# A change to a kernel

A Trainium2 kernel in raw Bass. Each change is traced through the code before it is run; then its result is given, and at the end why.

## The inputs

From the reference program:

~~~python
D_MODEL = 1024
BATCH = 1
SEQ = 256
DEPTH = 2
N_A_LAYERS = DEPTH // 2
N_B_LAYERS = DEPTH - N_A_LAYERS
D_RNN = D_MODEL
LRU_BLOCKS = 4
LRU_BLOCK_W = D_RNN // LRU_BLOCKS
CONV_W = 4
LRU_C = 8.0
N_HEADS = 8
HEAD_DIM = D_MODEL // N_HEADS
ROT_DIM = HEAD_DIM // 4
ROPE_THETA = 500000.0
MOBA_BLOCK = 256
MOBA_TOPK = 3
Q_CHUNK = 64
N_EXPERTS = 64
N_GROUPS = 8
TOPK_GROUPS = 4
TOPK_EXPERTS = 8
D_EXPERT = 256
D_SHARED = 256
ROUTED_SCALE = 2.5
MOE_ROW_BLOCK = 256
PLE_DIM = 256
DN_ALPHA = (2 * DEPTH) ** 0.25
DN_BETA = (8 * DEPTH) ** -0.25
LN_EPS = 1e-5
kernel_name = 'yoco_rglru_moba_moe_deepnorm'
~~~

The reference program's inputs, by name, type and shape:

~~~text
x: float32 [1, 256, 1024]
p: float32 [2, 1, 256, 256]
ln_g: float32 [2, 2, 1024]
ln_b: float32 [2, 2, 1024]
a_w_in: float32 [1, 1024, 2048]
a_b_in: float32 [1, 2048]
a_conv_w: float32 [1, 4, 1024]
a_conv_b: float32 [1, 1024]
a_gate_a_w: float32 [1, 4, 256, 256]
a_gate_a_b: float32 [1, 4, 256]
a_gate_i_w: float32 [1, 4, 256, 256]
a_gate_i_b: float32 [1, 4, 256]
a_lambda: float32 [1, 1024]
a_w_out: float32 [1, 1024, 1024]
kv_ln_g: float32 [1024]
kv_ln_b: float32 [1024]
w_kv: float32 [1024, 2048]
b_w_q: float32 [1, 1024, 1024]
b_w_o: float32 [1, 1024, 1024]
router_w: float32 [2, 1024, 64]
router_b: float32 [2, 64]
exp_w_gate: float32 [2, 64, 1024, 256]
exp_w_up: float32 [2, 64, 1024, 256]
exp_w_down: float32 [2, 64, 256, 1024]
sh_w_gate: float32 [2, 1024, 256]
sh_w_up: float32 [2, 1024, 256]
sh_w_down: float32 [2, 256, 1024]
ple_w: float32 [2, 256, 1024]
ple_gate_w: float32 [2, 1024, 1024]
~~~

## The kernel

This version passes the check below. Parts that the changes do not touch are left out, as marked.

~~~python
from contextlib import ExitStack
import numpy as np
import concourse.bass as bass
from concourse import mybir
F32 = mybir.dt.float32
F32R = mybir.dt.float32r
BF16 = mybir.dt.bfloat16
I32 = mybir.dt.int32
ALU = mybir.AluOpType
ACT = mybir.ActivationFunctionType
AX_X = mybir.AxisListType.X
P = 128
D = 1024
KC = D // P
T = 256
TC = T // P
HALF = 512
NH, DH = 8, 128
ROT = DH // 4
HR = ROT // 2
NE, NG, EPG = 64, 8, 8
TOPG, TOPE = 4, 8
# ... lines 23 to 32 left out
CAP = 64
NJ = T // CAP
OVER = 32
NCOL = NJ * NE + 1
NOBLK = NJ * NE
# ... lines 38 to 70 left out
SLOT_OF, FREED_BY = ring()
SEVEN = ("mix0", "pg0", "keys0", "query0", "mix1", "pg1")
SUM_ORDER = {"mix": ("t1", "t2", "s1", "s2", "s4", "s3", "t3", "e", "t4"),
# ... lines 74 to 80 stand in the diff
TABLE = 4 + OVER + 8
# ... lines 82 to 87 stand in the diff
R2_SIZE = 12 * P + 8 * ROT
GU = KC * 2 * DE
C_ID, C_IOTA, C_ROPE = 0, P, P + CAP
C_QM = C_ROPE + TC * 2 * ROT
C_LT = C_QM + (NJ - 1) * NE
C_KK = C_LT + NG * NG
C_S1 = C_KK + 8
C_KEY = C_S1 + 1
C_MAP = C_KEY + NE
C_OFF = C_MAP + 2 * NE
C_CM = C_OFF + NJ * NE
C_AI = C_CM + 4
C_N = C_AI + P
V_BIN, V_CW, V_CB, V_GA, V_GI, V_LAM, V_KG, V_KB, V_N = 0, 16, 48, 56, 64, 72, 80, 88, 96
def build(nc, xt_d, x_d, pt_d, cst_d, cstb_d, chan_d, rows_d, tab_d, win_d, gates_d, wout_d, shared_d,
          router_d, experts_d, ple_d, pgate_d, wkv_d, wq_d, wo_d, out_d):
    ctx = ExitStack()
    with ctx:
        def sb(name, shape, dt=F32):
            return ctx.enter_context(nc.sbuf_tensor(name, shape, dt))
# ... lines 108 to 122 left out
        cst = sb("cst", [P, C_N])
# ... lines 124 to 126 left out
        ident_b, upper_b, ones_b, causal_b = (bconst[:, i, :] for i in range(4))
# ... lines 128 to 152 left out
        oh = cut_split("onehot", [P, TC, 2 * P])
# ... lines 154 to 166 left out
        score, choice, cm, mrep, selm, w8 = (rt[:, i] for i in range(6))
        cmp2 = rt[:, 6:8]
        gtmp = sb("gtmp", [P, TC, 3, NG])
        sorting = sb("sorting", [P, 3 * NE])
        below, place = sorting[:, 0:NE], sorting[:, NE:3 * NE]
        m8 = place.rearrange("p (c g e) -> p c g e", c=TC, g=NG)
        top8 = sb("top8", [P, TC, 8])
        wsum = sb("wsum", [P, TC, 2])
        selb = sb("selb", [P, TC, 2, NE], BF16)
        spare = ptk[:, :, :].rearrange("p k t -> p (k t)")
        ovr = spare[:, 0:2 * (NJ - 1) * NE].rearrange("p (a n) -> p a n", a=2)
# ... lines 178 to 184 stand in the diff
        kT, vt, hkT = R[:, 0], R[:, 1].rearrange("p k t -> p (k t)").rearrange("p (c n) -> p c n", c=TC), R[:, 2]
        qT = sq
        mixed = R[:, 1].rearrange("p k t -> p (k t)").rearrange("p (c n) -> p c n", c=TC)
        oT = xT
        tokm = z
# ... lines 190 to 198 left out
        PS = ctx.enter_context(nc.psum_tensor("ps", [P, 8, HALF], F32))
# ... lines 200 to 209 left out
        def S(name):
            if name not in names:
                names[name] = sem(name)
            return names[name]
# ... lines 214 to 259 left out
        MIX = 7
# ... lines 261 to 263 left out
        for stage in SEVEN:
# ... lines 265 to 274 left out
        GATE_BANK = {"A": 0, "B": 2, "C": 1, "D": 3}
# ... lines 276 to 279 left out
        KQ_BANK = {"keys0": {"A": 0, "C": 1, "B": 2, "D": 3, "last": 2}, "query0": {"A": 4, "C": 5, "B": 6, "D": 7, "last": 6}}
# ... lines 281 to 283 left out
        KQ_JOINT = {"keys0": joint, "query0": flat[:, 3 * D:3 * D + HALF]}
        def kq_lhs(stage, c, j):
            return {"keys0": hkT, "query0": xT}[stage][:, 4 * j:4 * j + 4, own(c)]
        def kq_weight(stage, j, h):
            u, w = (loaded_at[f"{KQ_NAME[stage]}{2 * j + i}"][0] for i in range(2))
            return W[:, u:w + 1:w - u, :].rearrange("p u (k n) -> p u k n", k=2)[:, :, :, half(h)]
# ... lines 290 to 297 left out
        def half(h):
            return slice(h * HALF, h * HALF + HALF)
        def own(c):
            return slice(c * P, c * P + P)
        def link(eng, s, counter, ins):
            counter[0] += 1
            ins.then_inc(s, 1)
# ... lines 305 to 307 left out
        def _(sp):
            def load(name, src):
                sp.dma_start(unit(name), src).then_inc(unit_sem[loaded_at[name][0]], 16)
            def gate_up(L, p, src):
                sp.dma_start(E(SLOT_OF[p])[:, 0:GU], src[:, 0:GU]).then_inc(S(f"gu{p // 2 % 4}_loaded_{L}"), 16)
            def gate_up_part(L, p, src, part, k0, k1):
                ks = slice(k0 * 2 * DE, k1 * 2 * DE)
                sp.dma_start(E(SLOT_OF[p])[:, ks], src[:, ks]).then_inc(S(f"{GATE_UP[part]}{p // 2 % 4}_loaded_{L}"), 16)
            def down(L, p, src):
                sp.dma_start(E(SLOT_OF[p])[:, GU:EXPERT], src[:, GU:EXPERT]).then_inc(S(f"down{p // 2 % 4}_loaded_{L}"), 16)
# ... lines 318 to 337 left out
            sp.dma_start(cst[:, :], cst_d).then_inc(small, 16)
# ... lines 339 to 346 left out
            sp.wait_ge(S("sums"), sums_at["mix0", "t2"])
            sp.wait_ge(S("mix_mm"), 2)
# ... lines 349 to 409 left out
            sp.wait_ge(S("mix_mm"), MIX)
# ... lines 411 to 430 left out
            sp.wait_ge(S("sums"), sums_at["pg0", "t4"])
# ... lines 432 to 434 left out
            sp.wait_ge(S("k_mm"), 3)
            sp.wait_ge(S("sums"), sums_at["keys0", "t2"])
            for i in range(4):
                load(f"wo{i}", wo_d[i])
            sp.wait_ge(S("k_mm"), KQ)
            sp.wait_ge(S("q_mm"), 4)
            sp.wait_ge(S("sums"), sums_at["query0", "t4"])
# ... lines 442 to 451 left out
            sp.wait_ge(S("mix_mm"), 2 * MIX)
# ... lines 453 to 460 left out
        def _(pe):
            def mm(out, lhsT, rhs, first, last, shared_bank=False):
                return nc.tensor.matmul(out, lhsT, rhs, start=first, stop=last, skip_group_check=shared_bank)
            def bank(b, n=HALF):
                return PS[:, b, 0:n]
            pe.wait_ge(S("pads0"), 1)
# ... lines 467 to 513 left out
            def product(L, b, lhs, weight):
                for k in range(4):
                    m = mm(bank(b), lhs[:, k, :], weight[:, k, :], k == 0, k == 3)
                m.then_inc(S("mix_mm"), 1)
            def mix(L):
                A, C, B, E = (mix_bank(L, c, h) for c in range(TC) for h in range(2))
# ... lines 520 to 529 left out
                pe.wait_ge(S("first_out"), FIRST_OUT[f"mix{L}"])
                for k in range(4):
                    m = mm(bank(A), mix_lhs(L, 0, 1)[:, k, :], mix_weight(L, 1, 0)[:, k, :], False, k == 3, True)
                m.then_inc(S("mix_mm"), 1)
                pe.wait_ge(S("sums"), sums_at[f"mix{L}", "e"])
                for k in range(4):
                    m = mm(bank(C), SUM[3][:, k, :], mix_weight(L, 1, 1)[:, k, :], False, k == 3, True)
                m.then_inc(S("mix_mm"), 1)
                pe.wait_ge(S("sums"), sums_at[f"mix{L}", "t3"])
                product(L, E, SUM[2], mix_weight(L, 0, 1))
            def last_mix(L, i):
                if i == 0:
                    pe.wait_ge(S("sums"), sums_at[f"mix{L}", "t4"])
# ... lines 543 to 549 stand in the diff
                        pe.wait_ge(S(ready), count + j)
                    for k in range(4):
                        m = nc.tensor.transpose(PS[:, b + j, k * P:k * P + P],
                                                src[:, c, (4 * j + k) * P:(4 * j + k + 1) * P], ident)
                    m.then_inc(S(done), 1)
            def ple(L, c, h):
                for k in range(2):
                    m = mm(bank(4 + 2 * c + h), ptk[:, k, own(c)], kmajor(f"ple_{L}")[:, k, half(h)], k == 0, k == 1)
# ... lines 558 to 565 stand in the diff
                    mm(bank(2 * c + h), cst[:, C_AI:C_AI + P], x_res[:, c, half(h)], True, False, True)
                def sort():
                    pe.wait_ge(S("placed"), L + 1)
                    pe.wait_ge(S("rank_t_out"), L + 1)
                    for j in range(2):
                        mm(PS[:, 7, j * P:j * P + P], mwT[:, j * P:j * P + P], place, True, True)
                    mm(PS[:, 7, 2 * P:2 * P + NE], crep, place[:, 0:NE], True, True)
                    mm(PS[0:1, 7, 2 * P + NE:3 * P], cst[:, C_CM + 3:C_CM + 4], place[:, 0:NE], True, True
                       ).then_inc(S("sorted_mm"), 1)
                def gather(q, bank_no):
                    for kk in range(2):
                        k = 2 * q + kk
                        for j, part in enumerate((x_hi, x_lo)):
                            for c in range(TC):
                                m = mm(PS[:, bank_no, kk * 2 * P:(kk + 1) * 2 * P], part[:, c, k * P:k * P + P],
                                       oh[:, c, :], j == 0 and c == 0, j == 1 and c == TC - 1)
                    m.then_inc(S(f"gather_mm_{L}"), 1)
                def first_gather():
                    banks = (6, 5, 7)
                    def part(q, x, c, first):
                        for kk in range(2):
                            k = 2 * q + kk
# ... lines 588 to 595 stand in the diff
                        part(q, x_lo, 0, False)
# ... lines 597 to 603 stand in the diff
                        for h in range(2):
                            mm(bank(2 * c + h), ohT[:, own(c)], part[:, half(h)], False, False, True)
                def last_scatter(c, h):
                    mm(bank(2 * c + h), ohT[:, own(c)], y_hi[:, half(h)], False, False, True)
                    mm(bank(2 * c + h), ohT[:, own(c)], y_lo[:, half(h)], False, True, True).then_inc(S(f"summed_{L}"), 1)
# ... lines 609 to 619 left out
                residual(1, 0)
                for _ in range(3):
                    mm(bank(7), cst[:, C_AI:C_AI + P], x_res[:, 1, half(1)], True, True)
# ... lines 623 to 630 stand in the diff
                    m = mm(PS[:, 4, 2 * P:3 * P], selb[:, cc, :, :].rearrange("p a e -> p (a e)"), ones_b,
# ... lines 632 to 638 stand in the diff
                    pe.wait_ge(S(f"turned_{L}"), 4)
                    mm(PS[0:1, 7, 0:OVER], ovs[0:OVER, 0:1], ident[0:OVER, 0:OVER], True, True
                       ).then_inc(S("over_mm"), 1)
                def expert_group(g, it, b, slots, loads, first=False, own_gather=False, next_gather=False,
                                 shared=False, rests=(), rest_at=KC // 2, by_pairs=False):
                    rows = P // len(slots)
                    if own_gather:
                        pe.wait_ge(S(f"onehot_{L}"), it + 1)
# ... lines 647 to 685 left out
                    if next_gather:
                        pe.wait_ge(S(f"onehot_{L}"), it + 2)
# ... lines 688 to 752 left out
            def after(L):
# ... lines 754 to 775 left out
                pe.wait_ge(S("xT_out"), 12 * L + 4 + 2)
# ... lines 777 to 782 left out
                pe.wait_ge(S("first_out"), FIRST_OUT[stage])
# ... lines 784 to 786 left out
                pe.wait_ge(S("xT_out"), 12 * L + 4 + 4)
                pe.wait_ge(S("sums"), sums_at[stage, "s2"])
                product("B", GSUM[1], gate_sum(1))
                pe.wait_ge(S("first_out"), FIRST_OUT[stage] + 1)
# ... lines 791 to 809 left out
            def heads(c, b, count):
                pe.wait_ge(S("rope"), count)
                turn(tokm, c, b, "heads_mm")
            def kq_product(stage, b, lhs, weight, first=True):
# ... lines 814 to 830 stand in the diff
                pe.wait_ge(S("sums"), sums_at[stage, "s3"])
                kq_product(stage, "D", GSUM[2], kq_weight(stage, 0, 1))
            def kq_last(stage):
                pe.wait_ge(S("sums"), sums_at[stage, "t4"])
                kq_product(stage, "last", kq_lhs(stage, 1, 1), kq_weight(stage, 0, 0))
# ... lines 836 to 844 stand in the diff
            turn(x_res, 1, 2, "xT_mm")
            for i in range(4):
# ... lines 847 to 853 stand in the diff
            kq_last("keys0")
            kq_second("query0")
            heads(1, 2, 4)
            middle_products("query0")
            heads(0, 4, 6)
            kq_last("query0")
            def values_in(h, c, ks):
                project(hkT, "wv", c, h, 2 * h + c, "v_mm", ks)
            def head_scores(h):
# ... lines 863 to 868 left out
                mm(PS[:, b, 2 * P:3 * P], ident_b, causal_b, False, True, True).then_inc(S("score_mm"), 1)
# ... lines 870 to 929 left out
        def _(act):
            def a(out, in_, f, **kw):
                return nc.scalar.activation(out, in_, f, **kw)
# ... lines 933 to 935 left out
            def load_norm(n):
                act.dma_start(lnp[:, :, :], rows_d[2 * n * D:2 * (n + 1) * D].rearrange("(a l e) -> a l e", a=1, l=2)
                              .broadcast_to([P, 2, D])).then_inc(S("norm_loaded"), 16)
# ... lines 939 to 949 left out
            act.dma_start(rb[:, :, :], rows_d[8 * D:8 * D + LAYERS * NE].rearrange("(a l e) -> a l e", a=1, l=LAYERS)
                          .broadcast_to([P, LAYERS, NE])).then_inc(small, 16)
# ... lines 952 to 974 left out
            def copy_xT(n, c, b):
                for j in range(2):
                    act.wait_ge(S("xT_mm"), 4 * n + 2 * c + j + 1)
                    a(xT[:, 4 * j:4 * j + 4, own(c)], PS[:, b + j, :].rearrange("p (k s) -> p k s", k=4), ACT.Copy
                      ).then_inc(S("xT_out"), 1)
            def first_product(L):
                act.wait_ge(S("mix_mm"), MIX * L + 1)
                a(joint, PS[:, mix_bank(L, 0, 0), :], ACT.Copy).then_inc(S("first_out"), 1)
            def moe(L):
                def rounded(c):
                    act.wait_ge(S("x1_out"), 4 * L + 2 * c + 2)
                    if c == 0 and L == 0:
                        act.wait_ge(S("mix_mm"), MIX)
                    a(x_hi[:, c, :], x_res[:, c, :], ACT.Copy).then_inc(S("x_hi"), 1)
# ... lines 989 to 1008 left out
                a(mwT, PS[:, 4, 0:2 * P], ACT.Copy).then_inc(S("rank_t_out"), 1)
# ... lines 1010 to 1036 left out
            def first_gate_product(L):
                act.wait_ge(S("pgate_mm"), GATE * L + 1)
                a(joint, PS[:, GATE_BANK["A"], :], ACT.Copy).then_inc(S("first_out"), 1)
            def fifth_gate_product(L):
                act.wait_ge(S("pgate_mm"), GATE * L + 3)
                a(z[:, 1, half(1)], PS[:, GATE_BANK["C"], :], ACT.Copy).then_inc(S("first_out"), 1)
            def gate(L, n):
                c, at, w = OUT_PIECES[n]
                if n == 0:
                    act.wait_ge(S("pgate_mm"), GATE * L + 2)
                    src = PS[:, GATE_BANK["A"], :]
                else:
                    act.wait_ge(S("gate_sum"), 4 * L + n)
                    src = z[:, c, at:at + w]
                a(z[:, c, at:at + w], src, ACT.Sigmoid).then_inc(S("pgate"), 1)
# ... lines 1052 to 1067 left out
                      scale=chan[:, V_KG + k:V_KG + k + 1], bias=chan[:, V_KB + k:V_KB + k + 1]).then_inc(S("hT_out"), 1)
            def first_product_out(stage):
                act.wait_ge(S(KQ_MM[stage]), 1)
# ... lines 1071 to 1077 stand in the diff
            def heads_out(n, dst, c, b, done):
                act.wait_ge(S("heads_mm"), n)
                a(dst[:, 0:4, own(c)], PS[:, b, :].rearrange("p (k s) -> p k s", k=4), ACT.Copy).then_inc(S(done), 1)
            def values_out(n, h, c):
                act.wait_ge(S("v_mm"), n)
                a(vt[:, c, half(h)], PS[:, 2 * h + c, :], ACT.Copy).then_inc(S("v_out"), 1)
            deviation(KV_NORM, 0)
            gate(0, 2)
            kv_gain(0, 0, range(0, 4))
# ... lines 1087 to 1093 stand in the diff
            first_product_out("query0")
            third_out("keys0")
            heads_out(1, kT, 0, 0, "heads_act")
            second_out("query0")
            heads_out(3, kT, 1, 2, "heads_act")
            third_out("query0")
# ... lines 1100 to 1110 left out
            def turned(h):
# ... lines 1112 to 1114 left out
                a(prT[:, h % 4, :], PS[:, 6 + h % 2, 0:3 * P], ACT.Copy).then_inc(S("probT_out"), 1)
# ... lines 1116 to 1148 left out
        def _(pool):
            nc.gpsimd.memset(z[:, 0, 0:T], 0.0).then_inc(S("pads0"), 1)
            nc.gpsimd.memset(pads[:, :, 0:3], 0.0).then_inc(S("pads0"), 1)
# ... lines 1152 to 1158 stand in the diff
            count = [0]
            def step(ins):
                link(dve, chain, count, ins)
# ... lines 1162 to 1177 left out
            for b in range(KC):
# ... lines 1179 to 1182 left out
                for k in range(1, 4):
                    w = chan[:, V_CW + 8 * k + b:V_CW + 8 * k + b + 1]
                    ins = v.scalar_tensor_tensor(xc[:, b, :], x4[:, k:k + T], w, xc[:, b, :], ALU.mult, ALU.add)
                    if k < 3:
                        step(ins)
                    else:
                        ins.then_inc(S("conv"), 1)
# ... lines 1190 to 1199 left out
            def last_weight_sum(L):
                dve.wait_ge(S("mix_mm"), MIX * L + 1)
# ... lines 1202 to 1212 left out
            def recur(j):
# ... lines 1214 to 1218 left out
                for b in range(4 * j, 4 * j + 4):
                    ins = v.tensor_tensor_scan(xc[:, b, :], th[:, b, :], sq[:, b, :], 0.0, ALU.mult, ALU.add)
# ... lines 1221 to 1229 left out
            def half_stats(c, h, src):
                v.bn_stats(stats[:, c, h, :], src[:, c, half(h)]).then_inc(chain, 1)
# ... lines 1232 to 1249 left out
            def quarter_stats(i, z):
                v.bn_stats(stats[:, 1, i, :], z[:, 1, i * T:i * T + T]).then_inc(chain, 1)
# ... lines 1252 to 1270 left out
            def moe(L):
                z_in = (mixed, z)[L]
                A, C, B, E = (PS[:, mix_bank(L, c, h), :] for c in range(TC) for h in range(2))
                operand_sums(L)
                dve.wait_ge(S("mix_mm"), MIX * L + 2)
                scaled(z_in, 1, 1, C).then_inc(S("sums"), 1)
                last_weight_sum(L)
                dve.wait_ge(S("mix_mm"), MIX * L + 3)
                dve.wait_ge(S("first_out"), FIRST_OUT[f"mix{L}"])
# ... lines 1280 to 1284 left out
                dve.wait_ge(S("mix_mm"), MIX * L + 4)
                step(scaled(z_in, 0, 0, A))
                half_stats(0, 0, z_in)
                dve.wait_ge(S("mix_mm"), MIX * L + 5)
# ... lines 1289 to 1293 left out
                dve.wait_ge(S("mix_mm"), MIX * L + 6)
                step(added(z_in[:, 1, half(1)], z_in[:, 1, half(1)], E))
                step(added(z_in[:, 1, half(0)], z_in[:, 1, half(0)], E))
                quarter_stats(2, z_in)
# ... lines 1298 to 1304 stand in the diff
                def route(c):
                    dve.wait_ge(S("scored"), 2 * L + c + 1)
                    step(v.tensor_tensor(choice[:, c, :], score[:, c, :], rb[:, L, :], ALU.add))
# ... lines 1308 to 1332 stand in the diff
                    v.tensor_tensor(x_lo[:, c, :], x_res[:, c, :], x_hi[:, c, :].bitcast(F32), ALU.subtract
                                    ).then_inc(S("x_lo"), 1)
                route(0)
                route(1)
                def matches(out, ranks, count, rows):
# ... lines 1338 to 1351 stand in the diff
                low_part(0)
                low_part(1)
                step(v.tensor_tensor(w8, selm, score, ALU.mult))
                step(v.tensor_reduce(wsum[:, :, 0:1].rearrange("p c o -> p (c o)"), w8, AX_X, ALU.add))
                step(v.reciprocal(wsum[:, :, 1], wsum[:, :, 0]))
# ... lines 1357 to 1363 stand in the diff
                step(v.tensor_reduce(sortv[:, 1:2], below, AX_X, ALU.add))
                v.tensor_scalar(place, cst[:, C_MAP:C_MAP + 2 * NE], cst[:, C_CM + 2:C_CM + 3], sortv[:, 1:2],
                                ALU.subtract, ALU.is_equal).then_inc(S("placed"), 1)
                def sorted_tables():
                    dve.wait_ge(S("sorted_mm"), L + 1)
                    for c in range(TC):
                        ins = v.tensor_tensor(rankt[:, c, 0:NOBLK].rearrange("p (j e) -> p j e", j=NJ),
                                              PS[:, 7, c * NE:c * NE + NE].unsqueeze(1).broadcast_to([P, NJ, NE]),
# ... lines 1372 to 1378 stand in the diff
                                         ovr[:, 1, 0:NE].unsqueeze(1).broadcast_to([P, NJ - 1, NE]),
                                         cst[:, C_OFF + NE:C_OFF + NOBLK].rearrange("p (j e) -> p j e", j=NJ - 1),
                                         ALU.is_gt))
                    step(v.tensor_tensor_scan(ovr[:, 1, :], onesr[:, :], ovr[:, 0, :], 0.0, ALU.mult, ALU.add))
                    step(v.scalar_tensor_tensor(ovr[:, 0, :], ovr[:, 1, :], cst[:, C_S1:C_S1 + 1], ovr[:, 0, :],
# ... lines 1384 to 1393 stand in the diff
                    dve.wait_ge(S("over_mm"), 1 * L + 1)
                    step(v.tensor_scalar(tab[0:1, L, 0, 4:4 + OVER], PS[0:1, 7, 0:OVER], float(NOBLK), None, ALU.add))
                    v.tensor_scalar(tab[0:1, L, 1, 4:4 + OVER], tab[0:1, L, 0, 4:4 + OVER], NE - 1, None,
                                    ALU.bitwise_and).then_inc(S("table"), 1)
                def expert_group(g, it, first, gather_hots, weighted, hots_mid=False):
                    if gather_hots and not first and not hots_mid:
                        dve.wait_ge(S(f"gather_mm_{L}"), it * 4 + 4)
                        gather_hots().then_inc(S(f"onehot_{L}"), 1)
# ... lines 1402 to 1404 left out
                    if gather_hots and hots_mid:
                        dve.wait_ge(S(f"gather_mm_{L}"), it * 4 + 4)
                        gather_hots().then_inc(S(f"onehot_{L}"), 1)
# ... lines 1408 to 1423 left out
                    if first:
                        dve.wait_ge(S(f"gather_mm_{L}"), it * 4 + 4)
                        gather_hots().then_inc(S(f"onehot_{L}"), 1)
# ... lines 1427 to 1434 left out
                for g in range(GROUPS):
                    def hots():
                        for b in range(2):
                            for c in range(TC):
                                ins = one_hots(oh[:, c, b * P:b * P + P], c, g + 2 + b)
                        return ins
                    def weighted():
                        lo, hi, size, rows = group_at(g)
                        for c in range(TC):
                            ins = one_hots(ohw[:, c, :], c, g)
# ... lines 1445 to 1447 left out
                        for c in range(TC):
                            ins = v.tensor_tensor(ohw[:, c, :].rearrange("p (s r) -> p s r", s=size),
# ... lines 1450 to 1461 left out
                with dve.Fori(0, n) as i:
                    for b in range(2):
                        def hots():
                            cols = [column(0, i * 4 + (4 + s), NOBLK) for s in range(4)]
                            for s in range(4):
                                for c in range(TC):
                                    ins = v.tensor_scalar(oh[:, c, s * CAP:s * CAP + CAP], iota,
                                                          rankt[:, c, bass.ds(cols[s], 1)], None, ALU.is_equal)
                            return ins
                        def weighted():
                            cols = [column(0, i * 4 + (2 * b + s), NOBLK) for s in range(2)]
                            ps = [column(1, i * 4 + (2 * b + s), NE - 1) for s in range(2)]
                            for s in range(2):
                                for c in range(TC):
                                    ins = v.tensor_scalar(ohw[:, c, s * CAP:s * CAP + CAP], iota,
# ... lines 1477 to 1482 left out
            def gated(L, n):
                c, at, w = OUT_PIECES[n]
                cols = slice(at, at + w)
                dve.wait_ge(S("pgate"), 5 * L + n + 1)
                step(v.tensor_tensor(z[:, c, cols], z[:, c, cols], PS[:, 4 + 2 * c + at // HALF, at % HALF:at % HALF + w], ALU.mult))
                v.tensor_tensor(x_res[:, c, cols], x_res[:, c, cols], z[:, c, cols], ALU.add).then_inc(S("x_out"), 1)
            def gate_sums(L):
# ... lines 1490 to 1499 left out
                dve.wait_ge(S("xT_out"), 12 * L + 4 + 4)
# ... lines 1501 to 1517 left out
            def second_sum(stage):
# ... lines 1519 to 1521 left out
                if stage == "query0":
                    dve.wait_ge(S("k_mm"), 4)
# ... lines 1524 to 1541 left out
            def joined(L):
                dve.wait_ge(S("pgate_mm"), GATE * L + 4)
                dve.wait_ge(S("first_out"), FIRST_OUT[f"pg{L}"] + 1)
# ... lines 1545 to 1549 left out
                added(z[:, 0, half(1)], joint, PS[:, GATE_BANK["C"], :]).then_inc(S("gate_sum"), 1)
            def turned_x(c, b):
                for j in range(2):
                    dve.wait_ge(S("xT_mm"), 8 + 2 * c + j + 1)
                    v.tensor_copy(xT[:, 4 * j:4 * j + 4, own(c)],
                                  PS[:, b + j, :].rearrange("p (k s) -> p k s", k=4)).then_inc(S("xT_out"), 1)
            def joined_last(L):
                dve.wait_ge(S("pgate_mm"), GATE * L + 6)
                step(added(z[:, 1, half(0)], joint, PS[:, GATE_BANK["D"], :]))
                added(z[:, 1, half(1)], z[:, 1, half(1)], PS[:, GATE_BANK["D"], :]).then_inc(S("gate_sum"), 1)
                for i in range(2):
                    cols = slice(i * T, i * T + T)
                    dve.wait_ge(S("pgate_mm"), GATE * L + 7 + i)
                    added(z[:, 1, cols], z[:, 1, cols], PS[:, GATE_LAST[L][i], 0:T]).then_inc(S("gate_sum"), 1)
# ... lines 1564 to 1615 left out
            def rope(t, c, h):
                src = dst = tokm[:, c, half(h)].rearrange("p (h d) -> p h d", d=DH)
                tb = cst[:, C_ROPE + c * 2 * ROT:C_ROPE + (c + 1) * 2 * ROT]
                cc = tb[:, 0:ROT].unsqueeze(1).broadcast_to([P, 4, ROT])
# ... lines 1620 to 1623 left out
                if t % 4 == 0:
                    dve.wait_ge(S("copied"), t // 4 + 1)
                v.tensor_tensor(ropet[:, 0], src[:, :, 0:ROT], cc, ALU.mult)
                v.tensor_tensor(ropet[:, 1, :, 0:HR], src[:, :, HR:ROT], s_neg, ALU.mult)
                step(v.tensor_tensor(ropet[:, 1, :, HR:ROT], src[:, :, 0:HR], s_pos, ALU.mult))
# ... lines 1629 to 1635 stand in the diff
                dve.wait_ge(S(KQ_MM[stage]), 5)
                step(added(tokm[:, 0, half(1)], own_joint, PS[:, banks["C"], :]))
            def seventh_sums(stage):
                dve.wait_ge(S(KQ_MM[stage]), 6)
                step(added(tokm[:, 1, half(1)], tokm[:, 1, half(1)], PS[:, KQ_BANK[stage]["D"], :]))
                step(added(tokm[:, 1, half(0)], KQ_JOINT[stage], PS[:, KQ_BANK[stage]["D"], :]))
# ... lines 1642 to 1693 left out
            n = moe(1)
            after(1, n)
def constants():
# ... lines 1697 to 1703 stand in the diff
    rope = np.concatenate([cos, cos, -sin, sin], axis=1).reshape(TC, P, 2 * ROT).transpose(1, 0, 2)
    c[:, C_ROPE:C_ROPE + TC * 2 * ROT] = rope.reshape(P, -1)
    c[:, C_QM:C_QM + (NJ - 1) * NE] = np.arange(NE, NJ * NE) - NOBLK
    g = np.arange(NG)
    c[:, C_LT:C_LT + NG * NG] = (g[None, :] < g[:, None]).reshape(-1)
    c[:, C_KK:C_KK + 8] = 4 * np.arange(8)
# ... lines 1710 to 1716 left out
    rank_at[:FIXED] = -(1 + np.arange(FIXED))
    rank_at[small_at + large_at] = np.arange(NE - FIXED)
    c[:, C_KEY:C_KEY + NE] = e + np.where(e < FIXED, 1e6, 0)
# ... lines 1720 to 1726 stand in the diff
    c[:, C_CM + 2] = np.where(held < FIXED, -1 - held, 0)
    c[:, C_CM + 3] = held
    t = np.zeros((1, LAYERS, 4, TABLE), np.int32)
    t[:, :, 0, :] = NOBLK
    t[:, :, 0, 0:4] = TAIL + np.arange(4)
    t[:, :, 1, 0:4] = TAIL + np.arange(4)
# ... lines 1733 to 1740 left out
def kernel(x, p, ln_g, ln_b, a_w_in, a_b_in, a_conv_w, a_conv_b, a_gate_a_w, a_gate_a_b, a_gate_i_w,
# ... lines 1742 to 1765 left out
        np.stack([chunks(np.asarray(sh_w_gate)[i]), chunks(np.asarray(sh_w_up)[i])], axis=2).reshape(P, GU),
        chunks(np.asarray(sh_w_down)[i]).reshape(P, UNIT)], axis=1) for i in range(LAYERS)])
# ... lines 1768 to 1770 left out
    cst, cstb, tab = constants()
# ... lines 1772 to 1795 left out
~~~

## The check

Each version is built for the chip and then run in the instruction-level simulator with its race detector on. The run must end, and the outputs must be finite and agree with the reference within bounds. A version can fail by a data race, a semaphore race, a deadlock, NaN or inf, wrong values, a read of memory that it has not written, or a refusal by the build. The simulator fills memory that was never written with NaN and refuses most reads of bytes that still belong to an earlier tile.

## Change 1, to the kernel above

~~~diff
--- before.py
+++ after.py
@@ -74,7 +74,7 @@
              "pg": ("t1", "t2", "s1", "s2", "s4", "s3", "t3", "t4"),
              "keys": ("t1", "t2", "s1", "s2", "s4", "s3", "t3", "t4"),
              "query": ("t1", "s1", "s2", "s4", "s3", "t2", "t3", "t4")}
-FIRST_OUT = {"mix0": 1, "pg0": 2, "keys0": 4, "query0": 5, "mix1": 8, "pg1": 9}
+FIRST_OUT = {"mix0": 1, "pg0": 2, "keys0": 5, "query0": 6, "mix1": 9, "pg1": 10}
 assert FREED_BY[RESIDENT:RESIDENT + 2] == [0, 0]
 REST = rest_counts()
 assert sorted(SLOT_OF[TAIL:TAIL + 2]) == [0, 4] and sorted(SLOT_OF[TAIL + 2:]) == [5, 6]
@@ -82,6 +82,7 @@
 NITER_MIN = 1
 NITER_MAX = 1 + OVER // 4
 AWAY = 1000.0
+FAR = 3e38
 UNIT = 2048
 NUNITS = 18
 EXPERT = 3 * UNIT
@@ -178,7 +179,6 @@
         crep = spare[:, 2 * (NJ - 1) * NE:2 * (NJ - 1) * NE + P]
         ovs = sb("over_s", [P, 4])
         onesr = sb("ones_row", [P, (NJ - 1) * NE])
-        rank0 = sb("rank0", [P, TC, 4])
         sortv = sb("sortv", [P, 2])
         krow = rt[:, 6, 0, :]
         mwT = flat[:, 4 * D:4 * D + 2 * P]
@@ -543,7 +543,7 @@
                 for k in range(4):
                     m = mm(bank(6 + i, T), mix_lhs(L, 1, 1)[:, k, :], mix_weight(L, 0, 0)[:, k, i * T:i * T + T],
                            k == 0, k == 3)
-                m.then_inc(S(("mix_front", "mix_mm")[i]), 1)
+                m.then_inc(S(("front_mm", "mix_mm")[i]), 1)
             def turn(src, c, b, done, ready=None, count=0):
                 for j in range(2):
                     if ready:
@@ -558,8 +558,9 @@
                 return m
             def moe(L):
                 def router(c):
-                    pe.wait_ge(S("xT_out"), 12 * L + 2 * c + 2)
                     for k in range(KC):
+                        if k % 4 == 0:
+                            pe.wait_ge(S("xT_out"), 12 * L + 2 * c + k // 4 + 1)
                         m = mm(PS[:, 4 + 2 * c, 0:NE], xT[:, k, own(c)], routw[:, k, L * NE:L * NE + NE], k == 0, k == KC - 1)
                     m.then_inc(S("logit_mm"), 1)
                 def residual(c, h):
@@ -588,8 +589,12 @@
                             m = mm(PS[:, banks[q], kk * 2 * P:(kk + 1) * 2 * P], x[:, c, k * P:k * P + P], oh[:, c, :],
                                    first and kk == 0, x is x_lo and c == TC - 1 and kk == 1, True)
                         return m
-                    for q in range(3):
-                        for c in range(TC):
+                    for c in range(TC):
+                        if c == 0:
+                            pe.wait_ge(S("ranks_read"), 2 * L + 1)
+                        else:
+                            pe.wait_ge(S(f"onehot_{L}"), 1)
+                        for q in range(3):
                             part(q, x_hi, c, c == 0)
                     pe.wait_ge(S("x_lo"), 2 * L + 1)
                     for q in range(3):
@@ -597,7 +602,7 @@
                     pe.wait_ge(S("x_lo"), 2 * L + TC)
                     for q in range(3):
                         part(q, x_lo, 1, False).then_inc(S(f"gather_mm_{L}"), 1)
-                    pe.wait_ge(S("ranks_read"), L + 1)
+                    pe.wait_ge(S("ranks_read"), 2 * L + 2)
                     gather(3, 4)
                 def scatter(c):
                     for part in (y_hi, y_lo):
@@ -623,8 +628,8 @@
                 pe.wait_ge(S("picked"), TC * (L + 1))
                 for c in range(TC):
                     for cc in range(c + 1):
-                        mm(PS[:, 4, c * NE:c * NE + NE], upper_b if cc == c else ones_b, selb[:, cc, 0, :],
-                           cc == 0, cc == c)
+                        mm(PS[:, 5, c * NE:c * NE + NE], upper_b if cc == c else ones_b, selb[:, cc, 0, :],
+                           cc == 0, cc == c).then_inc(S("rank_mm"), 1)
                 for cc in range(TC):
                     mm(PS[:, 4, TC * NE:TC * NE + NE], ones_b, selb[:, cc, 0, :], cc == 0, cc == TC - 1)
                 for cc in range(TC):
@@ -632,7 +637,6 @@
                            cc == 0, cc == TC - 1)
                 m.then_inc(S("rank_mm"), 1)
                 residual(1, 1)
-                pe.wait_ge(S(f"onehot_{L}"), 1)
                 first_gather()
                 def overflow():
                     pe.wait_ge(S("over"), 1 * L + 1)
@@ -814,17 +818,28 @@
                 for k in range(4):
                     m = mm(bank(KQ_BANK[stage][b]), lhs[:, k, :], weight[:, k // 2, k % 2, :], first and k == 0, k == 3, not first)
                 m.then_inc(S(KQ_MM[stage]), 1)
+            def key_halves(j, front):
+                cols = slice(0, T) if front else slice(T, 2 * T)
+                lhs, weight = kq_lhs("keys0", 0, j), kq_weight("keys0", j, 0)
+                for k in range(4):
+                    m = mm(PS[:, 0 if front else 1, 0:T], lhs[:, k, :], weight[:, k // 2, k % 2, cols],
+                           j == 0 and k == 0, k == 3, j == 1)
+                return m
             def kq_second(stage):
                 pe.wait_ge(S("first_out"), FIRST_OUT[stage])
                 kq_product(stage, "A", kq_lhs(stage, 0, 1), kq_weight(stage, 1, 0), False)
             def middle_products(stage):
                 pe.wait_ge(S("sums"), sums_at[stage, "t1"])
                 pe.wait_ge(S("sums"), sums_at[stage, "s1"])
+                if stage == "keys0":
+                    pe.wait_ge(S("copied"), 1)
                 kq_product(stage, "C", GSUM[0], kq_sum(stage, 0))
                 pe.wait_ge(S("sums"), sums_at[stage, "t2"])
                 pe.wait_ge(S("sums"), sums_at[stage, "s2"])
+                if stage == "keys0":
+                    pe.wait_ge(S("xT_out"), 8 + 4)
                 kq_product(stage, "B", GSUM[1], kq_sum(stage, 1))
-                pe.wait_ge(S("first_out"), {"keys0": 6, "query0": 7}[stage])
+                pe.wait_ge(S("first_out"), {"keys0": 7, "query0": 8}[stage])
                 pe.wait_ge(S("sums"), sums_at[stage, "s4"])
                 kq_product(stage, "C", GSUM[3], kq_weight(stage, 1, 1), False)
                 pe.wait_ge(S("sums"), sums_at[stage, "t3"])
@@ -836,9 +851,13 @@
             for i in range(4):
                 arrived(pe, f"wk{i}")
             pe.wait_ge(S("hT_out"), 4)
-            kq_product("keys0", "A", kq_lhs("keys0", 0, 0), kq_weight("keys0", 0, 0))
+            key_halves(0, True).then_inc(S("front_mm"), 1)
             pe.wait_ge(S("hT_out"), KC)
-            kq_second("keys0")
+            key_halves(0, False).then_inc(S("k_mm"), 1)
+            pe.wait_ge(S("first_out"), FIRST_OUT["keys0"] - 1)
+            key_halves(1, True)
+            pe.wait_ge(S("first_out"), FIRST_OUT["keys0"])
+            key_halves(1, False).then_inc(S("k_mm"), 1)
             pe.wait_ge(S("x_out"), len(OUT_PIECES))
             pe.wait_ge(S("norm_z"), 2)
             turn(z, 1, 6, "hT_mm")
@@ -847,7 +866,6 @@
                 arrived(pe, f"wq{i}")
             pe.wait_ge(S("xT_out"), 8 + 2)
             kq_product("query0", "A", kq_lhs("query0", 0, 0), kq_weight("query0", 0, 0))
-            pe.wait_ge(S("xT_out"), 8 + 4)
             pe.wait_ge(S("hT_out"), 2 * KC)
             middle_products("keys0")
             heads(0, 0, 2)
@@ -1071,7 +1089,10 @@
                 a(KQ_JOINT[stage], PS[:, KQ_BANK[stage]["A"], :], ACT.Copy).then_inc(S("first_out"), 1)
             def second_out(stage):
                 act.wait_ge(S(KQ_MM[stage]), 2)
-                a(tokm[:, 0, half(0)], PS[:, KQ_BANK[stage]["A"], :], ACT.Copy).then_inc(S("copied"), 1)
+                out, src = tokm[:, 0, half(0)], PS[:, KQ_BANK[stage]["A"], :]
+                if stage == "keys0":
+                    out, src = out.rearrange("p (b t) -> p b t", b=2), PS[:, 0:2, 0:T]
+                a(out, src, ACT.Copy).then_inc(S("copied"), 1)
             def third_out(stage):
                 act.wait_ge(S(KQ_MM[stage]), 3)
                 a(tokm[:, 1, half(1)], PS[:, KQ_BANK[stage]["C"], :], ACT.Copy).then_inc(S("first_out"), 1)
@@ -1087,7 +1108,10 @@
             gate(0, 3)
             kv_gain(0, 0, range(4, 8))
             gate(0, 4)
-            first_product_out("keys0")
+            act.wait_ge(S("front_mm"), 2)
+            a(KQ_JOINT["keys0"][:, 0:T], PS[:, 0, 0:T], ACT.Copy).then_inc(S("first_out"), 1)
+            act.wait_ge(S("k_mm"), 1)
+            a(KQ_JOINT["keys0"][:, T:2 * T], PS[:, 1, 0:T], ACT.Copy).then_inc(S("first_out"), 1)
             deviation(KV_NORM, 1)
             second_out("keys0")
             kv_gain(1, 6)
@@ -1152,7 +1176,8 @@
             nc.gpsimd.memset(eps[:, :], LN_EPS).then_inc(S("pads0"), 1)
             nc.gpsimd.memset(onesr[:, :], 1.0).then_inc(S("pads0"), 1)
             nc.gpsimd.memset(rankt[:, :, NOBLK:NCOL], -AWAY).then_inc(S("pads0"), 1)
-            pool.wait_ge(S("pads0"), 5)
+            nc.gpsimd.memset(gtmp[:, :, 0, 4:NG], FAR).then_inc(S("pads0"), 1)
+            pool.wait_ge(S("pads0"), 6)
             nc.gpsimd.memset(ovs[:, 2:4], 0.0).then_inc(zero_ok, 1)
         @block.vector
         def _(dve):
@@ -1298,7 +1323,7 @@
                 quarter_stats(3, z_in)
                 for i in range(2):
                     cols = slice(i * T, i * T + T)
-                    dve.wait_ge(*((S("mix_front"), L + 1), (S("mix_mm"), MIX * L + MIX))[i])
+                    dve.wait_ge(*((S("front_mm"), 2 * L + 1), (S("mix_mm"), MIX * L + MIX))[i])
                     step(added(z_in[:, 1, cols], z_in[:, 1, cols], PS[:, 6 + i, 0:T]))
                     quarter_stats(i, z_in)
                 norm(3 * L, 1, "x1_out", z_in[:, 1, :], z_in, gains, n=4)
@@ -1308,25 +1333,19 @@
                     for g in range(NG):
                         ins = v.max(m8[:, c, g, :], choice[:, c, g * EPG:g * EPG + EPG])
                     step(ins)
-                    gs, gr, gm = (gtmp[:, c, i, :] for i in range(3))
+                    gs, kept = gtmp[:, c, 1, :], gtmp[:, c, 2, :]
                     step(v.tensor_tensor(gs, m8[:, c, :, 0], m8[:, c, :, 1], ALU.add))
-                    mine = gs.unsqueeze(2).broadcast_to([P, NG, NG])
-                    other = gs.unsqueeze(1).broadcast_to([P, NG, NG])
-                    above, equal = cmp2[:, 0, c, :], cmp2[:, 1, c, :]
-                    v.tensor_tensor(above.rearrange("p (a b) -> p a b", a=NG), other, mine, ALU.is_gt)
-                    step(v.tensor_tensor(equal.rearrange("p (a b) -> p a b", a=NG), other, mine, ALU.is_equal))
-                    step(v.tensor_tensor(equal, equal, cst[:, C_LT:C_LT + NE], ALU.mult))
-                    step(v.tensor_tensor(above, above, equal, ALU.add))
-                    step(v.tensor_reduce(gr, above.rearrange("p (a b) -> p a b", a=NG), AX_X, ALU.add))
-                    step(v.tensor_scalar(gm, gr, TOPG - 0.5, -1e30, ALU.is_gt, ALU.mult))
-                    step(v.tensor_tensor(cm[:, c, :].rearrange("p (a b) -> p a b", a=NG),
-                                         choice[:, c, :].rearrange("p (a b) -> p a b", a=NG),
-                                         gm.unsqueeze(2).broadcast_to([P, NG, EPG]), ALU.add))
+                    step(v.max(top8[:, c, :], gtmp[:, c, 0:2, :].rearrange("p a g -> p (a g)")[:, 4:2 * NG]))
+                    step(v.match_replace(kept, top8[:, c, :], gs, FAR))
+                    step(v.scalar_tensor_tensor(cm[:, c, :].rearrange("p (a b) -> p a b", a=NG),
+                                                kept.unsqueeze(2).broadcast_to([P, NG, EPG]), -1e30,
+                                                choice[:, c, :].rearrange("p (a b) -> p a b", a=NG), ALU.add, ALU.min))
                     step(v.max(top8[:, c, :], cm[:, c, :]))
                     step(v.match_replace(mrep[:, c, :], top8[:, c, :], cm[:, c, :], -3e38))
+                    v.tensor_tensor(selb[:, c, :, :], mrep[:, c, :].unsqueeze(1).broadcast_to([P, 2, NE]),
+                                    cm[:, c, :].unsqueeze(1).broadcast_to([P, 2, NE]), ALU.not_equal
+                                    ).then_inc(S("picked"), 1)
                     step(v.tensor_tensor(selm[:, c, :], mrep[:, c, :], cm[:, c, :], ALU.not_equal))
-                    v.tensor_copy(selb[:, c, :, :], selm[:, c, :].unsqueeze(1).broadcast_to([P, 2, NE])
-                                  ).then_inc(S("picked"), 1)
                 def low_part(c):
                     dve.wait_ge(S("x_hi"), 2 * L + c + 1)
                     dve.wait_ge(S("x1_out"), 4 * L + 2 * TC)
@@ -1338,14 +1357,13 @@
                     return v.tensor_tensor(out.rearrange("p (s r) -> p s r", s=count),
                                            iota[:, 0:rows].unsqueeze(1).broadcast_to([P, count, rows]),
                                            ranks.unsqueeze(2).broadcast_to([P, count, rows]), ALU.is_equal)
-                dve.wait_ge(S("rank_mm"), 1 * L + 1)
+                dve.wait_ge(S("rank_mm"), 4 * L + 3)
                 dve.wait_ge(S("picked"), TC * (L + 1))
-                step(v.scalar_tensor_tensor(mrep, PS[:, 4, 0:TC * NE].rearrange("p (c e) -> p c e", c=TC), AWAY, selm,
+                step(v.scalar_tensor_tensor(mrep, PS[:, 5, 0:TC * NE].rearrange("p (c e) -> p c e", c=TC), AWAY, selm,
                                             ALU.add, ALU.mult))
-                step(v.tensor_scalar(rank0[:, :, :], mrep[:, :, 0:4], -AWAY, None, ALU.add))
-                for c in range(TC):
-                    ins = matches(oh[:, c, :], rank0[:, c, :], 4, CAP)
-                ins.then_inc(S(f"onehot_{L}"), 1)
+                matches(oh[:, 0, :], mrep[:, 0, 0:4], 4, CAP).then_inc(S("ranks_read"), 1)
+                matches(oh[:, 1, :], mrep[:, 1, 0:4], 4, CAP).then_inc(S(f"onehot_{L}"), 1)
+                dve.wait_ge(S("rank_mm"), 4 * (L + 1))
                 v.tensor_copy(crep, PS[:, 4, 2 * P:3 * P])
                 v.scalar_tensor_tensor(krow, PS[:, 4, TC * NE:TC * NE + NE], float(NE), cst[:, C_KEY:C_KEY + NE],
                                        ALU.mult, ALU.add).then_inc(S("ranks_read"), 1)
@@ -1357,7 +1375,7 @@
                 for c in range(TC):
                     ins = v.tensor_scalar(w8[:, c, :], w8[:, c, :], wsum[:, c, 1:2], ROUTED_SCALE, ALU.mult, ALU.mult)
                 ins.then_inc(S("counted"), 1)
-                dve.wait_ge(S("ranks_read"), L + 1)
+                dve.wait_ge(S("ranks_read"), 2 * L + 2)
                 step(v.scalar_tensor_tensor(sortv[:, 0:1], crep[:, 0:1], cst[:, C_CM:C_CM + 1], cst[:, C_CM + 1:C_CM + 2],
                                             ALU.mult, ALU.add))
                 step(v.tensor_scalar(below, krow, sortv[:, 0:1], None, ALU.is_lt))
@@ -1372,7 +1390,7 @@
                                               cst[:, C_OFF:C_OFF + NOBLK].rearrange("p (j e) -> p j e", j=NJ), ALU.subtract)
                     v.tensor_copy(wgtt[:, :, :].rearrange("p c e -> p (c e)"), PS[:, 7, P:2 * P])
                     v.tensor_scalar(order[0:1, L, :], PS[0:1, 7, 2 * P + NE:3 * P], 0.0, None, ALU.add).then_inc(S("ordered"), 1)
-                    step(v.tensor_scalar(ovr[:, 1, 0:NE], PS[:, 7, 2 * P:2 * P + NE], AWAY, None, ALU.add))
+                    step(v.tensor_scalar(ovr[:, 1, 0:NE], PS[:, 7, 2 * P:2 * P + NE], 0.0, None, ALU.add))
                     dve.wait_ge(S("ordered"), L + 1)
                 def overflow_blocks():
                     step(v.tensor_tensor(ovr[:, 0, :].rearrange("p (j e) -> p j e", j=NJ - 1),
@@ -1384,10 +1402,10 @@
                                                 ALU.is_equal, ALU.mult))
                     step(v.scalar_tensor_tensor(ovr[:, 0, :], ovr[:, 0, :], 1.0, cst[:, C_QM:C_QM + (NJ - 1) * NE],
                                                 ALU.mult, ALU.mult, accum_out=ovs[:, 0:1]))
-                    v.tensor_scalar(gtmp[:, 0, 0, :], cst[:, C_KK:C_KK + 8], ovr[:, 1, (NJ - 1) * NE - 1:(NJ - 1) * NE], None,
+                    v.tensor_scalar(gtmp[:, 0, 2, :], cst[:, C_KK:C_KK + 8], ovr[:, 1, (NJ - 1) * NE - 1:(NJ - 1) * NE], None,
                                     ALU.is_lt).then_inc(S("over"), 1)
                     dve.wait_ge(S("over"), 1 * L + 1)
-                    step(v.tensor_reduce(ovs[:, 1:2], gtmp[:, 0, 0, :], AX_X, ALU.add))
+                    step(v.tensor_reduce(ovs[:, 1:2], gtmp[:, 0, 2, :], AX_X, ALU.add))
                     v.tensor_scalar(tab[0:1, L, 0, TABLE - 1:TABLE], ovs[0:1, 1:2], float(NITER_MIN), None, ALU.add)
                     v.tensor_scalar(tab[0:1, L, 0, TABLE - 2:TABLE - 1], ovs[0:1, 1:2], float(NITER_MIN - 1), None, ALU.add)
                 def overflow_table():
@@ -1629,7 +1647,7 @@
                 v.tensor_tensor(dst[:, :, 0:ROT], ropet[:, 0], ropet[:, 1], ALU.add).then_inc(S("rope"), 1)
             def middle_sums(stage):
                 dve.wait_ge(S(KQ_MM[stage]), 4)
-                dve.wait_ge(S("first_out"), {"keys0": 6, "query0": 7}[stage])
+                dve.wait_ge(S("first_out"), {"keys0": 7, "query0": 8}[stage])
                 own_joint, banks = KQ_JOINT[stage], KQ_BANK[stage]
                 step(added(own_joint, own_joint, PS[:, banks["B"], :]))
                 step(added(tokm[:, 1, half(1)], tokm[:, 1, half(1)], own_joint))
@@ -1697,7 +1715,7 @@
     c = np.zeros((P, C_N), np.float32)
     p = np.arange(P)
     c[:, C_ID:C_ID + P] = np.eye(P)
-    c[:, C_IOTA:C_IOTA + CAP] = np.arange(CAP)
+    c[:, C_IOTA:C_IOTA + CAP] = AWAY + np.arange(CAP)
     inv = np.float32(500000.0) ** (-np.arange(0, ROT, 2, dtype=np.float32) / np.float32(ROT))
     ang = np.arange(T, dtype=np.float32)[:, None] * inv[None, :]
     cos, sin = np.cos(ang), np.sin(ang)
@@ -1720,7 +1738,7 @@
     own = p[:, None] // NE == np.arange(2 * NE)[None, :] // NE
     c[:, C_MAP:C_MAP + 2 * NE] = np.where(own, np.tile(rank_at, 2)[None, :], 5e5)
     off = [np.zeros(NE)] + [cap + CAP * (j - 1) for j in range(1, NJ)]
-    c[:, C_OFF:C_OFF + NJ * NE] = AWAY + np.concatenate(off)
+    c[:, C_OFF:C_OFF + NJ * NE] = np.concatenate(off)
     held = p % NE
     c[:, C_CM] = np.where(held < FIXED, 0, NE)
     c[:, C_CM + 1] = np.where(held < FIXED, -1, held)
~~~

### Trace

1. Hunks in order.
- `FIRST_OUT` shifts by one from keys0 on.
- `FAR` is added and the `rank0` buffer removed.
- `mix_front` becomes `front_mm`.
- The router's `xT_out` wait is split over k.
- `first_gather` loops c outside q, waiting on `ranks_read` and `onehot`.
- Ranks move from bank 4 to bank 5, and every rank matmul increments `rank_mm`.
- `key_halves` spreads the keys0 product A over banks 0 and 1. New `copied` and `xT_out` waits enter `middle_products`.
- ACT copies the two halves out separately, and `second_out` reads both banks.
- Pool fills `gtmp[:, :, 0, 4:NG]`.
- DVE's group selection is rewritten with `max` and `match_replace`. `selb` comes straight from a compare.
- One-hots compare raw `mrep` with an iota shifted by AWAY. `C_OFF` loses AWAY.
- The overflow scratch moves to `gtmp[:, 0, 2, :]`.

2. `front_mm`: PE increments it in mix0 (1), in `key_halves(0, True)` (2) and in mix1 (3). DVE waits `2 * L + 1`, that is 1 and 3; ACT waits 2. All three increments come from PE, whose matmuls complete in program order per the Trainium skill (TensorE page), so each value names one matmul.

3. `first_out` on ACT: mix0 1, pg0 2 and 3, keys halves 4 and 5, query0 6, `third_out("keys0")` 7, `third_out("query0")` 8, mix1 9, pg1 10 and 11. The table gives 5, 6, 9, 10 and the literal dicts give 7 and 8. PE waits `FIRST_OUT["keys0"] - 1` = 4 before accumulating in bank 0 and 5 before bank 1. The numbers agree.

4. Values of `key_halves`. For j = 0 the k = 0 matmul starts each bank. For j = 1 nothing starts, so the has_written bits of columns 0:256 make it add. Front columns are 0:256 of `half(0)` and back columns are 256:512. `second_out` reads `PS[:, 0:2, 0:T]` into `(b t)`, with b the bank, so the column order is right. `KQ_JOINT` holds only the j = 0 product, copied before j = 1 adds. `k_mm` still reaches 1 and 2 here, so the later waits for 3 and KQ stand.

5. Does bank 1 get written too early? It was gate bank C, read by `fifth_gate_product` and `joined`. The back half waits `hT_out >= KC`; those row-0 values need the row-0 gate results, which follow `joined`'s `gate_sum`. The new product C in bank 1 could overwrite the keys A data, but `pe.wait_ge(S("copied"), 1)` follows ACT's read of both banks. `GATE_LAST` and the bank of the row-0 z transpose are on left-out lines. The split of the waits at 4 and KC fits a transpose over two banks, but it cannot be proved from the print.

6. The `xT_out >= 12` wait moved past C. Query A uses only row 0 under `8 + 2`. Bank 2, written by `turn(x_res, 1, 2, ...)`, is next written by product B, directly after the moved wait; D in bank 3 is later still. Nothing uses them uncovered.

7. Can the keys hand-off cycle? ACT issues `kv_gain(0, 0, range(4, 8))` before `gate(0, 4)` and only then waits `front_mm` 2 and `k_mm` 1. PE needs hT 4 and KC for those, both already behind on ACT, and then waits 4 and 5. `second_out` needs `k_mm` 2, which PE issues before any later wait. No cycle is present.

8. Router: xT chunks 0..3 need count 1 and chunks 4..7 need count 2 for row 0, 3 and 4 for row 1. `copy_xT` increments in that order on one engine, so the operands are covered. The transposes' bank arguments are on left-out lines.

9. `rank_mm`: c = 0 gives one increment, c = 1 gives two, and the count matmul gives the fourth. DVE waits `4 * L + 3` and `4 * (L + 1)`: 3, 4, then 7, 8. While PE still writes bank 4, DVE reads bank 5. The Trainium skill's PSUM page makes only the same bank and quadrant a collision, so this overlap is allowed.

10. Bank 5 is next written by `first_gather` (banks 6, 5, 7). PE waits `ranks_read >= 2 * L + 1`, incremented by the `oh[:, 0]` match. That match consumes `mrep`, which the scalar_tensor_tensor made from bank 5 and which is closed by `step`. `gather(3, 4)` waits `2 * L + 2`, after `crep` and `krow` have read bank 4. Per layer there are two increments: 1, 2, then 3, 4. The `oh[:, 1]` operand is guarded by `onehot` 1.

11. Gather accumulation: with c outside, c = 0, kk = 0 clears each bank; kk = 1 overwrites clear columns; c = 1 and `x_lo` add. Different q values use different banks, so no start erases another group. The old onehot wait's removal drops nothing for `x_hi`: PE's earlier `picked` wait stays.

12. Group selection. The slice `[4:16]` of rows 0 and 1 holds four FAR and eight `gs`. `max` returns four FAR and the four best sums. `match_replace` finds no FAR in `gs`, and replaces the four best by FAR; matching FAR against a replaced entry would change nothing. Then kept groups give `min(3e38 - 1e30, choice)` = choice, and others about -1e30, as before. Each dependent instruction passes through `step`. The operands have 12 and 8 elements, all in SBUF, starting at partition 0. The values remain finite.

13. `selb` and `selm` read `mrep` and `cm` unchanged; DVE's `picked` wait precedes overwriting `mrep`. `selm` is closed by `step`.

14. AWAY arithmetic: `mrep` is rank + 1000 if selected, otherwise 0. Iota is 1000..1063. Rank 5 matches row 5 and an unselected 0 matches none. `rankt` becomes rank + 1000 - off, matching when rank - off lies in the block's rows, 0..63 at most; unselected values are at most 0. Padding is -1000. Overflow compared count + 1000 > 1000 + off and now compares count > off. The printed readers of `C_OFF` agree, and integers this small are exact in fp32.

15. `gtmp` pads: Pool writes them once. Later DVE writes go to rows 1 and 2, and the overflow use was moved off row 0, so the pads survive into L = 1. Is DVE ordered after the memset? Pool waits `pads0 >= 6` before the memset that raises `zero_ok`. Which engine waits `zero_ok`, and where, is left out; no printed line shows a missing order. Elements 0:4 of row 0 are never read.

16. Weighing: counters, banks and arithmetic close on printed lines. The riskiest new access is the early write of bank 1, held back by `pe.wait_ge(S("hT_out"), KC)` and later by `copied`. Second is the FAR pad, whose order passes through `zero_ok`. No fault is established, so the forecast is a pass, with residual risk of a data race through the left-out lines.

Verdict before the run: it passes the check (chance of passing: 79 in 100).

### Result

The version passed the check. It also gave the right result on a Trainium2 chip.

## Why change 1 passed

A near version failed with a data race:

~~~text
PsumBankConflict: PSUM bank conflict (core 0): Activation READ(ps) and the earlier PE WRITE(ps) both use PSUM bank 0, partitions 0-31, and nothing orders them: the earlier instruction is PE instruction #1906 and engine Activation is only synchronized with PE instructions through #1902.
Prior Instruction I-5490 :  PE Matmult out=[dt.float32@ps_set+256:[[4096, 128], [1, 256]]] in=[dt.float32@weights_set+19712:[[36864, 128], [1, 256]], dt.float32@scratch_set+4864:[[6144, 128], [1, 128]]] start_tensor_calc=False stop_tensor_calc=True tile_size=(128, 128) tile_position=(0, 0)  update:S[k_mm]++1
[cut]
~~~

From that version to this one:

~~~diff
--- before.py
+++ after.py
@@ -823,6 +823,6 @@
                 lhs, weight = kq_lhs("keys0", 0, j), kq_weight("keys0", j, 0)
                 for k in range(4):
-                    m = mm(PS[:, KQ_BANK["keys0"]["A"], cols], lhs[:, k, :], weight[:, k // 2, k % 2, cols],
-                           j == 0 and k == 0, k == 3, j == 1 or not front)
+                    m = mm(PS[:, 0 if front else 1, 0:T], lhs[:, k, :], weight[:, k // 2, k % 2, cols],
+                           j == 0 and k == 0, k == 3, j == 1)
                 return m
             def kq_second(stage):
@@ -832,4 +832,6 @@
                 pe.wait_ge(S("sums"), sums_at[stage, "t1"])
                 pe.wait_ge(S("sums"), sums_at[stage, "s1"])
+                if stage == "keys0":
+                    pe.wait_ge(S("copied"), 1)
                 kq_product(stage, "C", GSUM[0], kq_sum(stage, 0))
                 pe.wait_ge(S("sums"), sums_at[stage, "t2"])
@@ -851,6 +853,6 @@
             pe.wait_ge(S("hT_out"), 4)
             key_halves(0, True).then_inc(S("front_mm"), 1)
+            pe.wait_ge(S("hT_out"), KC)
             key_halves(0, False).then_inc(S("k_mm"), 1)
-            pe.wait_ge(S("hT_out"), KC)
             pe.wait_ge(S("first_out"), FIRST_OUT["keys0"] - 1)
             key_halves(1, True)
@@ -1088,5 +1090,8 @@
             def second_out(stage):
                 act.wait_ge(S(KQ_MM[stage]), 2)
-                a(tokm[:, 0, half(0)], PS[:, KQ_BANK[stage]["A"], :], ACT.Copy).then_inc(S("copied"), 1)
+                out, src = tokm[:, 0, half(0)], PS[:, KQ_BANK[stage]["A"], :]
+                if stage == "keys0":
+                    out, src = out.rearrange("p (b t) -> p b t", b=2), PS[:, 0:2, 0:T]
+                a(out, src, ACT.Copy).then_inc(S("copied"), 1)
             def third_out(stage):
                 act.wait_ge(S(KQ_MM[stage]), 3)
@@ -1105,7 +1110,7 @@
             gate(0, 4)
             act.wait_ge(S("front_mm"), 2)
-            a(KQ_JOINT["keys0"][:, 0:T], PS[:, KQ_BANK["keys0"]["A"], 0:T], ACT.Copy).then_inc(S("first_out"), 1)
+            a(KQ_JOINT["keys0"][:, 0:T], PS[:, 0, 0:T], ACT.Copy).then_inc(S("first_out"), 1)
             act.wait_ge(S("k_mm"), 1)
-            a(KQ_JOINT["keys0"][:, T:2 * T], PS[:, KQ_BANK["keys0"]["A"], T:2 * T], ACT.Copy).then_inc(S("first_out"), 1)
+            a(KQ_JOINT["keys0"][:, T:2 * T], PS[:, 1, 0:T], ACT.Copy).then_inc(S("first_out"), 1)
             deviation(KV_NORM, 1)
             second_out("keys0")
~~~

The easiest place to break is the split of the first keys product into two column halves, so that ACT copies the front half while PE computes the back.

In the near version both halves lay in `KQ_BANK["keys0"]["A"]`, bank 0. ACT's front copy waited only for `front_mm` 2. PE went straight on to `key_halves(0, False)`, whose last matmul raises `k_mm`. The message shows this: ACT's READ is synchronized with PE through #1902, and the conflicting matmul is #1906, at `ps_set+256` with `update:S[k_mm]++1`. The distance of four equals the four matmuls of one half, and the j = 1 back half, which also raises `k_mm`, waits for `first_out` 5, after both copies; so the pair is the front copy against the j = 0 back half. Disjoint columns do not help: the message rejects the shared bank, and the Trainium skill's PSUM page says that two engines collide by bank and quadrant, not by address.

`PS[:, 0 if front else 1, 0:T]` now puts the back half in bank 1. The j = 1 halves still wait for `first_out` 4 (bank 0) and 5 (bank 1). Bank 1 brings duties of its own: `pe.wait_ge(S("hT_out"), KC)` now precedes its first write, `second_out` reads `PS[:, 0:2, 0:T]`, and product C, also in bank 1, waits for `copied` 1.

The trace in hindsight. The forecast was right. Steps 3 to 5 carry it: `first_out` 4 and 5 before the j = 1 adds, the two-bank read in `second_out`, and `copied` before C. The trace has a gap, though. It never names the central hazard, ACT's front copy overlapping PE's j = 0 back matmuls, nor says that separate banks are what makes it legal.

Step 5's release of bank 1 rested on left-out lines (`GATE_LAST`, the bank of the row-0 transpose), as did the `zero_ok` order in step 15. The simulator's pass found neither unordered in that run; the separate chip run gave the right result.

To carry over. When a PSUM product is split by columns so that one engine reads a part while PE writes the next, check that the parts lie in different banks, and that the added bank's earlier readers and its next writer are ordered by waits.
